# A change to a kernel

A Trainium2 kernel in Tile for eight cores. Each change is traced through the code before it is run; then its result is given, and at the end why.

## The inputs

From the reference program:

~~~python
D_MODEL = 1024
BATCH = 1
SEQ = 256
DEPTH = 1
GRID_W = 64
DA_HEADS = 4
DA_HEAD_DIM = 64
DA_V_DIM = 2 * DA_HEAD_DIM
DA_WIDTH = DA_HEADS * DA_V_DIM
Q_BLOCK = 128
ROPE_THETA = 10000.0
NA_HEADS = 8
NA_HEAD_DIM = 64
NA_WIDTH = NA_HEADS * NA_HEAD_DIM
NA_KH_MAX = 8
NA_KW = 16
N_BRANCHES = 2
IN_COLS = 3 * DA_WIDTH + 3 * NA_WIDTH + N_BRANCHES * D_MODEL
IN_SPLITS = (DA_WIDTH, 2 * DA_WIDTH, 3 * DA_WIDTH,
             3 * DA_WIDTH + NA_WIDTH, 3 * DA_WIDTH + 2 * NA_WIDTH,
             3 * DA_WIDTH + 3 * NA_WIDTH)
N_EXPERTS = 32
TOP_K = 4
D_EXPERT = 1024
SWIGLU_ALPHA = 1.702
SWIGLU_LIMIT = 7.0
MOE_BLOCK = 256
LN_EPS = 1e-5
RMS_EPS = 1e-5
DEEPNORM_ALPHA = (2 * DEPTH) ** 0.25
DEEPNORM_BETA = (8 * DEPTH) ** -0.25
kernel_name = "hybrid_diffattn_natten_moe_deepnorm"
~~~

The reference program's inputs, by name, type and shape, before any split over the cores:

~~~text
x: bfloat16 [1, 256, 1024]
w_in: bfloat16 [1, 1024, 5120]
b_in: bfloat16 [1, 5120]
lambda_q1: bfloat16 [1, 64]
lambda_k1: bfloat16 [1, 64]
lambda_q2: bfloat16 [1, 64]
lambda_k2: bfloat16 [1, 64]
subln_g: bfloat16 [1, 128]
rpb: bfloat16 [1, 8, 15, 31]
w_branch_da: bfloat16 [1, 512, 1024]
w_branch_na: bfloat16 [1, 512, 1024]
w_out: bfloat16 [1, 1024, 1024]
ln1_g: bfloat16 [1, 1024]
ln1_b: bfloat16 [1, 1024]
w_router: bfloat16 [1, 1024, 32]
b_router: bfloat16 [1, 32]
w_mlp1: bfloat16 [1, 32, 1024, 2048]
b_mlp1: bfloat16 [1, 32, 2048]
w_mlp2: bfloat16 [1, 32, 1024, 1024]
b_mlp2: bfloat16 [1, 32, 1024]
ln2_g: bfloat16 [1, 1024]
ln2_b: bfloat16 [1, 1024]
~~~

## The kernel

This version passes the check below. Parts that the changes do not touch are left out, as marked.

~~~python
import numpy as np
import concourse.bass as bass
from concourse import mybir
BF = mybir.dt.bfloat16
F32 = mybir.dt.float32
ALU = mybir.AluOpType
ACT = mybir.ActivationFunctionType
AX = mybir.AxisListType
ALL8 = ("core_a", "core_b", "hbm")
GROUPS = [list(range(8))]
ALPHA = float(2.0 ** 0.25)
LAM_INIT = 0.2
EPS = 1e-5
PIECES = ((0, 512), (512, 768), (768, 1024))
BIG = 512.0
def input_shard_spec():
    return {
        "rpb": (None, ALL8, None, None),
        "w_branch_da": (None, None, ALL8),
        "w_branch_na": (None, None, ALL8),
        "w_out": (None, None, ALL8),
        "w_mlp1": (None, ALL8, None, None),
        "b_mlp1": (None, ALL8, None),
        "w_mlp2": (None, ALL8, None, None),
        "b_mlp2": (None, ALL8, None),
    }
def _consts():
    import ml_dtypes
    P = 128
# ... lines 30 to 32 left out
    cos = np.tile(np.cos(ang), (4, 1))
    sin = np.tile(np.sin(ang), (4, 1))
# ... lines 35 to 39 left out
    mask = np.concatenate([np.tile(mask[m::2].reshape(32, 32, 2).transpose(0, 2, 1).reshape(32, 64)[::-1], (4, 1)) for m in range(2)], axis=1)
    parts = dict(cos=cos, sin=sin, mask=mask)
    offs, o = {}, 0
    for n, a in parts.items():
        offs[n] = (o, o + a.shape[1])
        o += a.shape[1]
    return np.concatenate(list(parts.values()), axis=1).astype(ml_dtypes.bfloat16), offs
def kernel(tc, ins, outs):
    nc = tc.nc
    out = outs[0]
    P = 128
    const_np, offs = _consts()
    const_dram = nc.inline_tensor(const_np, name="kconst")
    ps_ = nc.sync.partition_id()
    pa_ = nc.scalar.partition_id()
    pv_ = nc.vector.partition_id()
    pv4 = nc.snap(pv_ * 4, engines=[mybir.EngineType.DVE])
    pv128 = nc.snap(pv_ * 128, engines=[mybir.EngineType.DVE])
    pp_ = nc.gpsimd.partition_id()
    import contextlib
    with contextlib.ExitStack() as stack:
        cp = stack.enter_context(tc.sbuf_pool(name="cp", bufs=1))
        w1p = stack.enter_context(tc.sbuf_pool(name="w1p", bufs=1))
        w2p = stack.enter_context(tc.sbuf_pool(name="w2p", bufs=1))
        ap_ = stack.enter_context(tc.sbuf_pool(name="ap", bufs=1))
        tp = stack.enter_context(tc.sbuf_pool(name="tp", bufs=10))
        sp = stack.enter_context(tc.sbuf_pool(name="sp", bufs=2))
        psp = stack.enter_context(tc.psum_pool(name="psp", bufs=8))
        def psum(dt=F32, name="ps"):
            n = 512 if dt == F32 else 1024
            return psp.tile([P, n], dt, name=name, tag="ps")
        def order_after(d, first, reason):
            tc.add_manual_dep(d.ins, first.ins.name, mybir.DependencyInfo(mybir.DependencyClass.NoSync, mybir.DependencyReason.DATA), reason=reason)
            return d
        x_sb = cp.tile([P, 2, 1024], BF, name="x_sb", tag="tA")
        x = ins["x"]
        nc.sync.dma_start(out=x_sb[:], in_=x[0].rearrange("(p c) d -> p c d", c=2))
        const = cp.tile([P, const_np.shape[1]], BF, name="const")
        ident = cp.tile([P, 128], BF, name="ident")
        iof = cp.tile([P, 128], BF, name="iof")
        dif = cp.tile([P, 128], F32, name="dif")
        nc.gpsimd.iota(dif[:], pattern=[[-1, 128]], base=0, channel_multiplier=1, allow_small_or_imprecise_dtypes=True)
        dfl = cp.tile([P, 128], F32, name="dfl")
        nc.gpsimd.iota(dfl[:], pattern=[[-32, 4], [1, 32]], base=-31, channel_multiplier=1, allow_small_or_imprecise_dtypes=True)
        nc.gpsimd.iota(iof[:], pattern=[[1, 128]], base=0, channel_multiplier=0, allow_small_or_imprecise_dtypes=True)
        nc.vector.tensor_scalar(out=ident[:], in0=dif[:], scalar1=0.0, scalar2=None, op0=ALU.is_equal)
        perm = cp.tile([P, 128], BF, name="perm")
        dv = dif[:].rearrange("p (b h f) -> p b h f", b=2, h=2)
# ... lines 88 to 90 left out
        flip = cp.tile([P, 128], BF, name="flip")
        nc.vector.tensor_scalar(out=flip[:], in0=dfl[:], scalar1=0.0, scalar2=None, op0=ALU.is_equal)
        lst = cp.tile([P, 128], BF, name="lst")
        nc.vector.tensor_scalar(out=lst[:], in0=dif[:], scalar1=0.0, scalar2=None, op0=ALU.is_lt)
        bits = cp.tile([1, 4], F32, name="bits")
        for i in range(4):
            nc.vector.memset(bits[:, i:i + 1], float(1 << i))
        warm = cp.tile([1, 1], F32, name="warm")
        nc.vector.memset(warm[:], 0.0)
        nc.scalar.activation(warm[:], warm[:], ACT.Exp)
        def cst(n):
            a, b = offs[n]
            return const[:, a:b]
        w_in = ins["w_in"]
        wda = cp.tile([P, 8, 3, 128], BF, name="wda", tag="tB")
        wna = cp.tile([P, 8, 3, 64], BF, name="wna", tag="tE")
        wgt = cp.tile([P, 8, 2, 128], BF, name="wgt", tag="tC")
# ... lines 108 to 111 left out
        for s in range(3):
            nc.sync.dma_start(out=wda[:, :, s, :], in_=da_v[:, :, s, bass.ds(h_s, 1), :].rearrange("p j h c -> p j (h c)"))
        for s in range(3):
            nc.sync.dma_start(out=wna[:, :, s, :], in_=na_v[:, :, s, bass.ds(ps_, 1), :].rearrange("p j h c -> p j (h c)"))
        for s in range(2):
            nc.sync.dma_start(out=wgt[:, :, s, :], in_=g_v[:, :, s, bass.ds(ps_, 1), :].rearrange("p j h c -> p j (h c)"))
        b_in = ins["b_in"]
        h_a = pa_ // 2
        b40 = cp.tile([40, 128], BF, name="b40")
        nc.scalar.dma_start(out=b40[:], in_=b_in[0].rearrange("(h c) -> h c", c=128))
        b80 = cp.tile([80, 64], BF, name="b80")
        nc.scalar.dma_start(out=b80[:], in_=b_in[0].rearrange("(h c) -> h c", c=64))
        bv = cp.tile([1, 192], BF, name="bv")
        nc.scalar.dma_start(out=bv[:, 0:128], in_=b_in[0, 1024:1536].rearrange("(h c) -> h c", c=128)[bass.ds(h_a, 1), :])
        nc.scalar.dma_start(out=bv[:, 128:192], in_=b_in[0, 2560:3072].rearrange("(h c) -> h c", c=64)[bass.ds(pa_, 1), :])
        nc.scalar.dma_start(out=const[:], in_=const_dram[:, :])
        rpb = ins["rpb"]
        toep = cp.tile([P, 4, 66], BF, name="toep")
        for r in range(4):
            src = bass.AP(tensor=rpb[0, 0, 0, 0:1].tensor, offset=(7 - r) * 31 + 14 - 62, ap=[[2, 32], [31, 4], [1, 65]])
            nc.scalar.dma_start(out=toep[32 * r:32 * r + 32, :, 0:65], in_=src)
        lamt = cp.tile([1, 4, 64], BF, name="lamt")
        for i, n in enumerate(["lambda_q1", "lambda_q2", "lambda_k1", "lambda_k2"]):
            nc.gpsimd.dma_start(out=lamt[:, i, :], in_=ins[n][0:1, :])
        subg = cp.tile([P, 1], BF, name="subg")
        nc.gpsimd.dma_start(out=subg[:], in_=ins["subln_g"][0, :].rearrange("(p o) -> p o", o=1))
        wbda = cp.tile([64, 4, 2, 128], BF, name="wbda")
        nc.sync.dma_start(out=wbda[:], in_=ins["w_branch_da"][0].rearrange("(h q s) c -> q h s c", q=64, s=2))
        wbna = cp.tile([P, 4, 128], BF, name="wbna")
        nc.sync.dma_start(out=wbna[:], in_=ins["w_branch_na"][0].rearrange("(p s) c -> p s c", s=4))
        wo = cp.tile([P, 8, 128], BF, name="wo")
        nc.sync.dma_start(out=wo[:], in_=ins["w_out"][0].rearrange("(p s) c -> p s c", s=8))
        wr = cp.tile([P, 8, 32], BF, name="wr")
        nc.gpsimd.dma_start(out=wr[:], in_=ins["w_router"][0].rearrange("(j p) c -> p j c", p=P))
        gb = cp.tile([16, 128], BF, name="gb")
        nc.gpsimd.dma_start(out=gb[0:8, :], in_=ins["ln1_g"][0].rearrange("(j p) -> j p", p=P))
        nc.gpsimd.dma_start(out=gb[8:16, :], in_=ins["ln1_b"][0].rearrange("(j p) -> j p", p=P))
        brt = cp.tile([P, 32], BF, name="brt")
        nc.gpsimd.dma_start(out=brt[:], in_=bass_bcast(ins["b_router"][0:1, :], P))
        b1 = cp.tile([4, 2048], BF, name="b1")
        nc.gpsimd.dma_start(out=b1[:], in_=ins["b_mlp1"][0])
        b2 = cp.tile([4, 1024], BF, name="b2")
        nc.gpsimd.dma_start(out=b2[:], in_=ins["b_mlp2"][0])
        g2s = cp.tile([4, 2, 256], BF, name="g2s")
        for i, n in enumerate(["ln2_g", "ln2_b"]):
            nc.gpsimd.dma_start(out=g2s[:, i, :], in_=ins[n][0].rearrange("(q f) -> q f", q=4))
        W1, W2 = ins["w_mlp1"], ins["w_mlp2"]
        NW1, NW2 = 19, 8
        w1b = [w1p.tile([P, 2048], BF, name=f"w1b{i}") for i in range(NW1)]
        w2b = [w2p.tile([P, 2, 1024], BF, name=f"w2b{i}") for i in range(NW2)]
        w1o = [[], [], [], []]
        w2o = [[], [], [], []]
        for e in range(4):
            for j in range(8):
                if e * 8 + j < NW1:
                    w1o[e] += [(1, e, j, 0, 1024), (1, e, j, 1024, 2048)]
                else:
                    w1o[e] += [(1, e, j, 0, 2048)]
            if e == 2:
                w2o[e] += [(2, e, i, 0, 1024) for i in range(4)]
            elif e < 2:
                w2o[e] += [(2, e, i, h, h + 512) for i in range(4) for h in (0, 512)]
            else:
                w2o[e] += [(2, e, i, a, b) for a, b in PIECES for i in range(4)]
        order = w1o[0] + w2o[0] + w1o[1] + w2o[1] + w1o[2] + w1o[3] + w2o[2] + w2o[3]
        early = 48 + 2 * (NW1 - 16)
        def slot_of(l):
            return (1, (l[1] * 8 + l[2]) % NW1) if l[0] == 1 else (2, (l[1] * 4 + l[2]) % NW2)
        def w1t(e, j):
            return w1b[(e * 8 + j) % NW1]
        def w2t(e, m):
            return w2b[(e * 4 + m // 2) % NW2][:, m % 2]
        def load(k, e, j, a, b):
            if k == 1:
                return nc.sync.dma_start(out=w1t(e, j)[:, a:b], in_=W1[0, e, j * P:(j + 1) * P, a:b])
            return nc.sync.dma_start(
                out=w2b[(e * 4 + j) % NW2][:, :, a:b],
                in_=W2[0, e, j * 2 * P:(j + 1) * 2 * P, a:b].rearrange("(m p) c -> p m c", p=P))
        flow = []
        for l in order[:early]:
# ... lines 192 to 194 left out
            back, i = size, len(flow) - 2
            while i >= 0 and back + flow[i][1] <= 5:
                back += flow[i][1]
                i -= 1
            if i >= 0:
                tc.add_manual_dep(d.ins, flow[i][0].ins.name, mybir.DependencyInfo(mybir.DependencyClass.Sync, mybir.DependencyReason.DATA), reason="bounded queue")
        ones = cp.tile([P, 128], BF, name="ones")
        nc.vector.memset(ones[:], 1.0)
        epsr = cp.tile([1, 132], F32, name="epsr")
# ... lines 204 to 206 left out
        nhalf = cp.tile([P, 2], F32, name="nhalf")
        nc.vector.memset(nhalf[:], -0.5)
        xT = cp.tile([P, 8, 256], BF, name="xT", tag="tD")
        for c in range(2):
            pt = psum(BF, "xtp")
            for j in range(8):
                nc.tensor.transpose(pt[:, j * 128:(j + 1) * 128], x_sb[:, c, j * 128:(j + 1) * 128], ident[:])
            v = pt[:].rearrange("p (j t) -> p j t", j=8)
            nc.vector.tensor_copy(xT[:, 0:4, c * P:(c + 1) * P], v[:, 0:4, :])
            nc.scalar.copy(xT[:, 4:8, c * P:(c + 1) * P], v[:, 4:8, :])
        xs = cp.tile([P, 256], F32, name="xs")
        xs_i = nc.vector.tensor_scalar(out=xs[:], in0=xT[:, bass.ds(pv_, 1), :].rearrange("p o t -> p (o t)"), scalar1=ALPHA, scalar2=None, op0=ALU.mult)
        pbt = psum(BF, "pbt")
        nc.tensor.transpose(pbt[:, 0:40], b40[:], ident[0:40, 0:40])
        nc.tensor.transpose(pbt[0:64, 64:144], b80[:], ident[0:80, 0:80])
        ball = cp.tile([P, 40], F32, name="ball")
        nc.vector.tensor_copy(ball[:], pbt[:, 0:40])
        ball64 = cp.tile([64, 80], F32, name="ball64")
        nc.vector.tensor_copy(ball64[:], pbt[0:64, 64:144])
        bcol = cp.tile([P, 6], F32, name="bcol")
# ... lines 227 to 233 left out
        bias_na = cp.tile([P, 2, 256], BF, name="bias_na")
# ... lines 235 to 245 left out
        qk = tp.tile([P, 2, 256], BF, name="qk", tag="t1k")
# ... lines 247 to 250 left out
        t1 = tp.tile([P, 2, 256], BF, name="t1", tag="t1k")
        nc.vector.tensor_tensor(out=t1[:], in0=qk[:], in1=cst("cos").unsqueeze(1).to_broadcast([P, 2, 256]), op=ALU.mult)
        t2 = tp.tile([P, 2, 256], BF, name="t2", tag="t1k")
        nc.vector.tensor_tensor(out=t2[:], in0=psr[:].rearrange("p (s t) -> p s t", s=2), in1=cst("sin").unsqueeze(1).to_broadcast([P, 2, 256]), op=ALU.mult)
        kr = tp.tile([P, 256], BF, name="kr", tag="t1k")
        nc.vector.tensor_tensor(out=kr[:], in0=t1[:, 1, :], in1=t2[:, 1, :], op=ALU.add)
        qr = tp.tile([P, 128], BF, name="qr", tag="t1k")
# ... lines 258 to 266 left out
        v_sb = cp.tile([P, 2, 192], BF, name="v_sb")
# ... lines 268 to 272 left out
        qn = cp.tile([64, 2, 256], BF, name="qn")
        nc.vector.tensor_scalar(out=qn[:, 0, :], in0=psn[0:64, 0:256], scalar1=bcol[0:64, 2:3], scalar2=0.125, op0=ALU.add, op1=ALU.mult)
        nc.scalar.activation(qn[:, 1, :], psn[0:64, 256:512], ACT.Identity, bias=bcol[0:64, 3:4])
        lprod = tp.tile([1, 2, 64], F32, name="lprod", tag="t1k")
        nc.vector.tensor_tensor(out=lprod[:], in0=lamt[:, 0:2, :], in1=lamt[:, 2:4, :], op=ALU.mult)
        lsum = cp.tile([1, 2], F32, name="lsum")
        nc.vector.tensor_reduce(out=lsum[:], in_=lprod[:], axis=AX.X, op=ALU.add)
        lexp = cp.tile([1, 2], F32, name="lexp")
        nc.scalar.activation(lexp[:], lsum[:], ACT.Exp)
        nlam1 = cp.tile([1, 1], F32, name="nlam1")
# ... lines 283 to 285 left out
        neglam = cp.tile([P, 1], F32, name="neglam")
        nc.vector.tensor_copy(neglam[:], plam[:, 0:1])
        sg02 = cp.tile([P, 1], F32, name="sg02")
        nc.vector.tensor_scalar(out=sg02[:], in0=subg[:], scalar1=(1.0 - LAM_INIT) * 128.0 ** 0.5, scalar2=None, op0=ALU.mult)
        ss = [psum(name="ss0"), psum(name="ss1")]
        mx = cp.tile([P, 2], F32, name="mx")
        nmx = cp.tile([P, 2], F32, name="nmx")
        sums = cp.tile([P, 2], F32, name="sums")
        pp = tp.tile([P, 2, 256], BF, name="pp", tag="t1k")
# ... lines 295 to 300 left out
        nmax = cp.tile([P, 2], F32, name="nmax")
        nneg = cp.tile([P, 2], F32, name="nneg")
        nsum = cp.tile([P, 2], F32, name="nsum")
        pn = tp.tile([P, 2, 256], BF, name="pn", tag="t1k")
# ... lines 305 to 316 left out
        bgh = cp.tile([P, 2], F32, name="bgh")
        nc.vector.tensor_scalar(out=bgh[:], in0=bcol[:, 4:6], scalar1=0.5, scalar2=None, op0=ALU.mult)
        gth = cp.tile([P, 2, 256], F32, name="gth")
        for s in range(2):
            nc.scalar.activation(gth[:, s, :], psg[:, s * 256:(s + 1) * 256], ACT.Tanh, bias=bgh[:, s:s + 1], scale=0.5)
        rs = cp.tile([P, 2], F32, name="rs")
        nc.vector.reciprocal(rs[:], sums[:])
        rl = cp.tile([P, 1], F32, name="rl")
        nc.vector.tensor_tensor(out=rl[:], in0=rs[:, 1:2], in1=neglam[:], op=ALU.mult)
        wa = tp.tile([P, 256], BF, name="wa", tag="t1k")
        nc.vector.tensor_scalar(out=wa[:], in0=pp[:, 0, :], scalar1=rs[:, 0:1], scalar2=None, op0=ALU.mult)
        ww = tp.tile([P, 256], BF, name="ww", tag="t1k")
        nc.vector.scalar_tensor_tensor(out=ww[:], in0=pp[:, 1, :], scalar=rl[:], in1=wa[:], op0=ALU.mult, op1=ALU.add)
        nrec = cp.tile([P, 2], F32, name="nrec")
        nc.vector.reciprocal(nrec[:], nsum[:])
        pnn = tp.tile([P, 2, 256], BF, name="pnn", tag="t1k")
# ... lines 333 to 335 left out
        for k in range(2):
            nc.tensor.transpose(pwt[:, k * 128:(k + 1) * 128], ww[:, k * 128:(k + 1) * 128], ident[:])
        wT = tp.tile([P, 2, 128], BF, name="wT", tag="t1k")
        nc.vector.tensor_copy(wT[:].rearrange("p k q -> p (k q)"), pwt[:, 0:256])
# ... lines 340 to 343 left out
        for k in range(2):
            for m in range(2):
                nc.tensor.transpose(pnt[:, k * 256 + m * 128:k * 256 + (m + 1) * 128], pnn[:, m, k * 128:(k + 1) * 128], ident[:])
        pT = tp.tile([P, 2, 256], BF, name="pT", tag="t1k")
        nc.vector.tensor_copy(pT[:].rearrange("p k q -> p (k q)"), pnt[:, 0:512])
# ... lines 349 to 351 left out
        nbT = tp.tile([64, 256], BF, name="nbT", tag="t1k")
        nc.scalar.copy(nbT[:], psnb[0:64, 0:256])
        sq = tp.tile([P, 128], F32, name="sq", tag="t1k")
        ssq = cp.tile([P, 1], F32, name="ssq")
        nc.scalar.activation(sq[:], pso[:, 0:128], ACT.Square, accum_out=ssq[:])
        rr = cp.tile([P, 1], F32, name="rr")
        msq = cp.tile([P, 1], F32, name="msq")
        nc.vector.tensor_scalar(out=msq[:], in0=ssq[:], scalar1=128.0 * EPS, scalar2=None, op0=ALU.add)
        nc.gpsimd.tensor_tensor(out=rr[:], in0=msq[:], in1=nhalf[:, 0:1], op=ALU.pow)
        oa = tp.tile([P, 128], BF, name="oa", tag="t1k")
        nc.vector.tensor_scalar(out=oa[:], in0=pso[:, 0:128], scalar1=rr[:], scalar2=None, op0=ALU.mult)
        pat = psum(BF, "pat")
        nc.tensor.transpose(pat[:, 0:128], oa[:], ident[:])
        aT = cp.tile([P, 128], BF, name="aT")
        nc.vector.tensor_scalar(out=aT[:], in0=pat[:, 0:128], scalar1=sg02[:], scalar2=None, op0=ALU.mult)
        aall = cp.tile([64, 2, 8, 128], BF, name="aall")
        nball = cp.tile([P, 4, 256], BF, name="nball", tag="tA")
        with tc.collective(replica_groups=GROUPS, shared_outs=[aall[:], nball[:]], sems=2) as cc:
            inc1 = cc.remote_dma_broadcast_einops(aall[:], aT[:], remote_sem=cc.sems[0], repeat="R (q s) f -> S q s R f", sizes=dict(s=2))
            inc2 = cc.remote_dma_broadcast_einops(nball[:], nbT[:], remote_sem=cc.sems[1], repeat="R (q s) f -> S (R q) s f", sizes=dict(s=4))
            cc.wait_inc(cc.sems[0], inc1, acquire=[aall[:]])
            cc.wait_inc(cc.sems[1], inc2, acquire=[nball[:]])
        late = {}
        def consts_late():
            pgb = psum(BF, "pgb")
            nc.tensor.transpose(pgb[:, 0:16], gb[:], ident[0:16, 0:16])
            gbc = cp.tile([P, 2, 8], F32, name="gbc")
            nc.vector.tensor_copy(gbc[:].rearrange("p a j -> p (a j)"), pgb[:, 0:16])
            gw = cp.tile([P, 8, 2, 32], BF, name="gw")
# ... lines 381 to 385 left out
            cgb = cp.tile([P, 2, 32], F32, name="cgb")
            nc.vector.tensor_copy(cgb[:, 0, :], pcg[:, 0:32])
            nc.vector.tensor_tensor(out=cgb[:, 1, :], in0=pcg[:, 32:64], in1=brt[:], op=ALU.add)
            gws = cp.tile([P, 32], F32, name="gws")
            nc.vector.tensor_copy(gws[:], gw[:, bass.ds(pv_, 1), 0, :].rearrange("p o k -> p (o k)"))
            blk4 = cp.tile([P, 32], F32, name="blk4")
            order_after(nc.vector.tensor_reduce(out=blk4[:], in_=ident[:].rearrange("p (b k) -> p b k", k=4), axis=AX.X, op=ALU.add), mg_i, "after the merge")
            bdf = cp.tile([P, 128], F32, name="bdf")
            nc.vector.tensor_scalar(out=bdf[:].rearrange("p (b k) -> p b k", k=4), in0=blk4[:].unsqueeze(2).to_broadcast([P, 32, 4]), scalar1=0.25, scalar2=None, op0=ALU.mult)
            sel = cp.tile([16, 2, 128], BF, name="sel")
            for i in range(2):
                order_after(nc.vector.tensor_copy(sel[:, i, :], ident[0:16, bass.ds(pv_ + 8 * i, 1)].to_broadcast([16, 128])), mg_i, "after the merge")
            sel4 = cp.tile([4, 128], BF, name="sel4")
            order_after(nc.vector.tensor_copy(sel4[:].rearrange("k (a q) -> k a q", q=4), ident[0:4, 0:4].unsqueeze(1).to_broadcast([4, 32, 4])), mg_i, "after the merge")
            pgs = psum(name="pgs")
            for i in range(2):
                nc.tensor.matmul(pgs[:, i * 128:(i + 1) * 128], sel[:, i, :], gb[:], start=True, stop=True)
            pg2 = psum(name="pg2")
            nc.tensor.matmul(pg2[:], sel4[:], g2s[:].rearrange("q i f -> q (i f)"), start=True, stop=True)
            gbsA = cp.tile([P, 2, 128], F32, name="gbsA")
            nc.vector.tensor_scalar(out=gbsA[:], in0=pgs[:, 0:256].rearrange("p (i f) -> p i f", i=2), scalar1=ALPHA, scalar2=None, op0=ALU.mult)
            g2 = cp.tile([P, 2, 256], BF, name="g2")
            nc.scalar.copy(g2[:].rearrange("p i f -> p (i f)"), pg2[:])
            oneh = cp.tile([4, 4, 128], BF, name="oneh")
            order_after(nc.vector.tensor_copy(oneh[:], ident[0:4, 0:4].unsqueeze(2).to_broadcast([4, 4, 128])), mg_i, "after the merge")
            late.update(gbc=gbc, cgb=cgb, gws=gws, bdf=bdf, oneh=oneh, gbsA=gbsA, g2=g2)
        psy = psum(name="psy")
        for h in range(4):
            for s in range(2):
                nc.tensor.matmul(psy[:, 0:256], wbda[:, h, s, :], aall[:, s, 2 * h:2 * h + 2, :].rearrange("p r t -> p (r t)"), start=(h == 0 and s == 0), stop=(h == 3 and s == 1))
        for s in range(4):
            nc.tensor.matmul(psy[:, 256:512], wbna[:, s, :], nball[:, s, :], start=(s == 0), stop=(s == 3))
        ma = tp.tile([P, 256], F32, name="ma", tag="t1k")
        nc.vector.scalar_tensor_tensor(out=ma[:], in0=gth[:, 0, :], scalar=1.0, in1=psy[:, 0:256], op0=ALU.add, op1=ALU.mult)
        mb_ = tp.tile([P, 256], F32, name="mb_", tag="t1k")
        nc.vector.scalar_tensor_tensor(out=mb_[:], in0=gth[:, 1, :], scalar=1.0, in1=psy[:, 256:512], op0=ALU.add, op1=ALU.mult)
        mg = tp.tile([P, 256], BF, name="mg", tag="t1k")
        mg_i = nc.vector.tensor_tensor(out=mg[:], in0=ma[:], in1=mb_[:], op=ALU.add)
        mall = cp.tile([P, 8, 256], BF, name="mall", tag="tB")
        with tc.collective(replica_groups=GROUPS, shared_outs=[mall[:]], sems=1) as cc:
            inc = cc.remote_dma_broadcast_einops(mall[:], mg[:], remote_sem=cc.sems[0], repeat="R (q s) f -> S (R q) s f", sizes=dict(s=8))
            consts_late()
            cc.wait_inc(cc.sems[0], inc, acquire=[mall[:]])
        gbc, cgb, gws, bdf, oneh, gbsA, g2 = (late[n] for n in ("gbc", "cgb", "gws", "bdf", "oneh", "gbsA", "g2"))
        psz = psum(name="psz")
        for j in range(8):
            nc.tensor.matmul(psz[:, 0:256], wo[:, j, :], mall[:, j, :], start=(j == 0), stop=(j == 7))
        zT = tp.tile([P, 256], F32, name="zT", tag="t1k")
        nc.vector.scalar_tensor_tensor(out=zT[:], in0=psz[:, 0:256], scalar=0.5, in1=xs[:], op0=ALU.mult, op1=ALU.add)
        zTb = tp.tile([P, 256], BF, name="zTb", tag="t1k")
        nc.scalar.copy(zTb[:], zT[:])
        psl = psum(name="psl")
        for c in range(2):
            nc.tensor.matmul(psl[:, c * 32:(c + 1) * 32], zT[:, c * P:(c + 1) * P], gws[:], start=True, stop=True)
        pzt = psum(BF, "pzt")
        for c in range(2):
            nc.tensor.transpose(pzt[:, c * 128:(c + 1) * 128], zTb[:, c * P:(c + 1) * P], ident[:])
        zb = cp.tile([P, 2, 128], BF, name="zb")
        nc.scalar.copy(zb[:].rearrange("p c k -> p (c k)"), pzt[:, 0:256])
        stl = cp.tile([P, 2, 38], F32, name="stl")
        nc.vector.tensor_copy(stl[:, :, 0:32], psl[:, 0:64].rearrange("p (c k) -> p c k", c=2))
        for c in range(2):
            nc.vector.bn_stats(out=stl[:, c, 32:38], in_=pzt[:, c * 128:(c + 1) * 128])
        stall = cp.tile([P, 8, 76], F32, name="stall", tag="tE")
        zall = cp.tile([P, 8, 256], BF, name="zall", tag="tA")
        with tc.collective(replica_groups=GROUPS, shared_outs=[stall[:], zall[:]], sems=2) as cc:
            inc1 = cc.remote_dma_broadcast_einops(stall[:], stl[:].rearrange("p c k -> p (c k)"), remote_sem=cc.sems[0], repeat="R p f -> S p R f")
            inc2 = cc.remote_dma_broadcast_einops(zall[:], zb[:].rearrange("p c k -> p (c k)"), remote_sem=cc.sems[1], repeat="R p f -> S p R f")
            cc.wait_inc(cc.sems[0], inc1, acquire=[stall[:]])
            cc.wait_inc(cc.sems[1], inc2, acquire=[zall[:]])
        mv = cp.tile([P, 2, 2], F32, name="mv")
        st6 = tp.tile([P, 2, 48], F32, name="st6", tag="t1k")
        nc.vector.tensor_copy(st6[:].rearrange("p c (r k) -> p c r k", k=6), stall[:].rearrange("p r (c k) -> p c r k", c=2)[:, :, :, 32:38])
        for c in range(2):
            nc.vector.bn_aggr(out=mv[:, c, :], in_=st6[:, c, :])
        rstd = cp.tile([P, 2], F32, name="rstd")
        vare = cp.tile([P, 2], F32, name="vare")
        nc.vector.tensor_scalar(out=vare[:], in0=mv[:, :, 1], scalar1=EPS, scalar2=None, op0=ALU.add)
        nc.gpsimd.tensor_tensor(out=rstd[:], in0=vare[:], in1=nhalf[:], op=ALU.pow)
        nmu = cp.tile([P, 2], F32, name="nmu")
        nc.vector.tensor_scalar(out=nmu[:], in0=mv[:, :, 0], scalar1=-1.0, scalar2=None, op0=ALU.mult)
        nmr = cp.tile([P, 2], F32, name="nmr")
        nc.vector.tensor_tensor(out=nmr[:], in0=nmu[:], in1=rstd[:], op=ALU.mult)
        xh = cp.tile([P, 2, 8, 128], BF, name="xh", tag="tC")
        for c in range(2):
            nc.scalar.activation(xh[:, c], zall[:].rearrange("p r (c k) -> p c r k", c=2)[:, c], ACT.Identity, bias=nmr[:, c:c + 1], scale=rstd[:, c:c + 1])
        lraw = tp.tile([P, 2, 32], F32, name="lraw", tag="t1k")
        nc.vector.tensor_reduce(out=lraw[:], in_=stall[:].rearrange("p r (c k) -> p c k r", c=2)[:, :, 0:32, :], axis=AX.X, op=ALU.add)
        lg = tp.tile([P, 2, 32], F32, name="lg", tag="t1k")
        lg2 = cp.tile([P, 2, 32], F32, name="lg2")
        top8 = cp.tile([P, 2, 8], F32, name="top8")
        mk4 = cp.tile([P, 2, 4], BF, name="mk4")
# ... lines 478 to 485 left out
        nm4 = cp.tile([P, 2, 4], BF, name="nm4")
# ... lines 487 to 491 left out
        nc.tensor.matmul(ppos[:, 8:12], ones[:], mk4[:, 1, :], start=False, stop=False)
        nc.tensor.matmul(ppos[:, 0:8], ident[:], nm4[:].rearrange("p c e -> p (c e)"), start=False, stop=True)
        pos = cp.tile([P, 8], BF, name="pos")
        nc.vector.tensor_copy(pos[:], ppos[:, 0:8])
        S = cp.tile([P, 2, 4, 128], BF, name="S")
        def select(p):
            nc.vector.tensor_tensor(
                out=S[:].rearrange("p c e s -> p (c e) s"),
                in0=iof[:].unsqueeze(1).to_broadcast([P, 8, 128]),
                in1=p[:].unsqueeze(2).to_broadcast([P, 8, 128]),
                op=ALU.is_equal,
            )
        select(pos)
        cnt4 = cp.tile([1, 4], F32, name="cnt4")
        nc.vector.tensor_copy(cnt4[:], ppos[0:1, 8:12])
        cs = cp.tile([1, 4], F32, name="cs")
        big = cp.tile([1, 4], F32, name="big")
# ... lines 509 to 511 left out
        flag = cp.tile([1, 1], mybir.dt.int32, name="flag")
        nc.vector.tensor_tensor(out=flag[:], in0=cs[:, 0:1], in1=cs[:, 2:3], op=ALU.max)
        xg = cp.tile([P, 8, 4, 128], BF, name="xg", tag="tB")
        def gather():
            for j in range(8):
                pxg = psum(name="pxg")
                for c in range(2):
                    nc.tensor.matmul(pxg[:], xh[:, c, j, :], S[:, c].rearrange("p e s -> p (e s)"), start=(c == 0), stop=(c == 1))
                dst = xg[:, j].rearrange("p e s -> p (e s)")
                if j % 2 == 0:
                    nc.vector.tensor_scalar(out=dst, in0=pxg[:], scalar1=gbc[:, 0, j:j + 1], scalar2=gbc[:, 1, j:j + 1], op0=ALU.mult, op1=ALU.add)
                else:
                    nc.scalar.activation(dst, pxg[:], ACT.Identity, bias=gbc[:, 1, j:j + 1], scale=gbc[:, 0, j:j + 1])
        gather()
        gt4 = cp.tile([P, 2, 4], BF, name="gt4")
        g4T = cp.tile([4, 256], BF, name="g4T")
        xres = cp.tile([P, 2, 1024], BF, name="xres", tag="tD")
        def gating():
            ntop = cp.tile([P, 2], F32, name="ntop")
            nc.vector.tensor_scalar(out=ntop[:], in0=top8[:, :, 0], scalar1=-1.0, scalar2=None, op0=ALU.mult)
            ex = ap_.tile([P, 2, 32], F32, name="ex", tag="ex")
            gu = ap_.tile([P, 2, 32], F32, name="gu", tag="gu")
            gsum = cp.tile([P, 2], F32, name="gsum")
# ... lines 535 to 537 left out
            grec = cp.tile([P, 2], F32, name="grec")
            nc.vector.reciprocal(grec[:], gsum[:])
            for c in range(2):
                nc.vector.tensor_scalar(out=gt4[:, c, :], in0=gu[:, c, bass.ds(pv4, 4)], scalar1=grec[:, c:c + 1], scalar2=None, op0=ALU.mult)
            nc.gpsimd.memset(xres[:], 0.0)
            xsl = ap_.tile([P, 2, 128], F32, name="xsl", tag="xsl")
            for c in range(2):
                nc.vector.tensor_scalar(out=xsl[:, c, :], in0=zb[:, c, :], scalar1=nmu[:, c:c + 1], scalar2=rstd[:, c:c + 1], op0=ALU.add, op1=ALU.mult)
            nc.vector.tensor_tensor(out=xsl[:], in0=xsl[:], in1=gbsA[:, 0, :].unsqueeze(1).to_broadcast([P, 2, 128]), op=ALU.mult)
            nc.vector.tensor_tensor(out=xres[:, :, bass.ds(pv128, 128)], in0=xsl[:], in1=gbsA[:, 1, :].unsqueeze(1).to_broadcast([P, 2, 128]), op=ALU.add)
            pg4 = psum(BF, "pg4")
            for c in range(2):
                nc.tensor.transpose(pg4[0:4, c * 128:(c + 1) * 128], gt4[:, c, :], ident[:])
            nc.scalar.copy(g4T[:], pg4[0:4, 0:256])
        gating()
        SG = cp.tile([P, 2, 4, 128], BF, name="SG")
        def gate_select():
            nc.vector.tensor_tensor(
                out=SG[:].rearrange("p c e s -> p (c e) s"),
                in0=S[:].rearrange("p c e s -> p (c e) s"),
                in1=gt4[:].rearrange("p c e -> p (c e)").unsqueeze(2).to_broadcast([P, 8, 128]),
                op=ALU.mult,
            )
        gate_select()
        part = cp.tile([P, 2, 1024], BF, name="part")
        def moe(caps, base):
            blocks, place = [], {}
            for e in range(4):
                if blocks and caps[e] == 64 and blocks[-1] == [e - 1] and caps[e - 1] == 64:
                    blocks[-1].append(e)
                else:
                    blocks.append([e])
                place[e] = len(blocks) - 1, 64 * (len(blocks[-1]) - 1)
            rows = [sum(caps[e] for e in b) for b in blocks]
            held = {}
            todo = list(order)
            for l in todo[:early]:
                held[slot_of(l)] = l[:3]
                if base:
                    load(*l)
            todo = todo[early:]
            done = set()
            chain = []
            def refill(k, e):
                done.update((k, e, j) for j in range(8))
                while todo:
                    l = todo[0]
                    slot = slot_of(l)
                    if held[slot] not in done and held[slot] != l[:3]:
                        return
                    held[slot] = l[:3]
                    d = load(*todo.pop(0))
                    if chain:
                        tc.add_manual_dep(d.ins, chain[-1].ins.name, mybir.DependencyInfo(mybir.DependencyClass.NoSync, mybir.DependencyReason.DATA), reason="stream order")
                    chain.append(d)
            if base:
                pb = cp.tile([P, 8], BF, name="pb")
                nc.vector.tensor_scalar(out=pb[:], in0=pos[:], scalar1=-float(base), scalar2=None, op0=ALU.add)
                select(pb)
                gather()
                gate_select()
            SGT = ap_.tile([P, 4, 256], BF, name="SGT", tag="SGT")
            ysb = ap_.tile([P, 4, 1024], BF, name="ysb", tag="ysb")
            acc = part if base else xres
            pouts, hps, actT, ybs = {}, {}, {}, {}
            def gated():
                for b, es in enumerate(blocks):
                    psg_ = psum(BF, "psg_")
                    for e in es:
                        p0 = place[e][1]
                        for c in range(2):
                            nc.tensor.transpose(psg_[p0:p0 + caps[e], c * 128:(c + 1) * 128], SG[:, c, e, 0:caps[e]], ident[:])
                    nc.scalar.copy(SGT[0:rows[b], b, :], psg_[0:rows[b], 0:256])
            regions = [(0, 0, 512, 0, 0), (1, 0, 512, 1, 0)]
            regions += [(c, a, b, k, c * 256) for k, (a, b) in ((2, PIECES[1]), (3, PIECES[2])) for c in range(2)]
            opened = set()
            def into(k, o, n, lhsT, rhs, last=False):
                mm = nc.tensor.matmul(pouts[k][:, o:o + n], lhsT, rhs, start=k not in opened, stop=last)
                opened.add(k)
                return mm
            def out_start():
                for k in range(4):
                    pouts[k] = psum(name="po")
                for c, a, b, k, o in regions:
                    if k == 0:
                        into(k, o, b - a, ident[:], acc[:, c, a:b])
                    if not base:
                        into(k, o, b - a, g4T[:, c * 128:(c + 1) * 128], b2[:, a:b])
            def out_add(blk, piece=None, after=None):
                rs = [r for r in regions if piece is None or PIECES[piece] == (r[1], r[2])]
                for n, (c, a, b, k, o) in enumerate(rs):
                    last = piece is not None and (k < 2 or c == 1)
                    mm = into(k, o, b - a, SGT[0:rows[blk], blk, c * 128:(c + 1) * 128], ysb[0:rows[blk], blk, a:b], last)
                    if after is not None and n == 0:
                        tc.add_manual_dep(mm.ins, after.ins.name, mybir.DependencyInfo(mybir.DependencyClass.NoSync, mybir.DependencyReason.DATA), reason="last products first")
            def last_mm(i, ms):
                a, b = PIECES[i]
                C, p0 = caps[3], place[3][1]
                if i not in ybs:
                    ybs[i] = psum(name="yb")
                for m in ms:
                    mm = nc.tensor.matmul(ybs[i][p0:p0 + C, 0:b - a], actT[3][:, m, 0:C], w2t(3, m)[:, a:b], start=(m == 0), stop=(m == 7))
                return mm
            def last_out(i):
                a, b = PIECES[i]
                C = caps[3]
                blk, p0 = place[3]
                nc.scalar.mul(ysb[p0:p0 + C, blk, a:b], ybs[i][p0:p0 + C, 0:b - a], 0.5)
            def last_add(i, after=None):
                out_add(place[3][0], i, after)
                if i == 0:
                    nc.scalar.copy(part[:, 0, 0:512], pouts[0][:])
                    nc.vector.tensor_tensor(out=part[:, 1, 0:512], in0=pouts[1][:], in1=acc[:, 1, 0:512], op=ALU.add)
                else:
                    a, b = PIECES[i]
                    nc.vector.tensor_tensor(out=part[:, :, a:b], in0=pouts[1 + i][:].rearrange("p (c f) -> p c f", c=2), in1=acc[:, :, a:b], op=ALU.add)
            def mlp1_mm(e, j, m, gl):
                C = caps[e]
                mb = 256 // C
                o = ((m % mb) * 2 + gl) * C
                dst = hps[e][m // mb][:, o:o + C]
                if j < 0:
                    lhs = b1[:].rearrange("e (i t) -> e t i", t=2)[:, gl, m * 128:(m + 1) * 128]
                    nc.tensor.matmul(dst, lhs, oneh[:, e, 0:C], start=(m % mb == 0 and gl == 0), stop=False)
                else:
                    lhs = w1t(e, j)[:].rearrange("p (i t) -> p t i", t=2)[:, gl, m * 128:(m + 1) * 128]
                    nc.tensor.matmul(dst, lhs, xg[:, j, e, 0:C], start=False, stop=(j == 7 and m % mb == mb - 1 and gl == 1))
            def mlp1a(e):
                actT[e] = sp.tile([P, 8, 128], BF, name="actT", tag="actT")
                hps[e] = [psum(name="hp") for _ in range(8 * caps[e] // 256)]
                for j in range(-1, 4):
                    for m in range(8):
                        for gl in range(2):
                            mlp1_mm(e, j, m, gl)
            def mlp1b(e):
                C = caps[e]
                mb = 256 // C
                for b in range(8 // mb):
# ... lines 676 to 682 left out
                    gl = sp.tile([P, mb, C], BF, name="gl", tag="gl")
                    nc.vector.tensor_scalar(out=gl[:], in0=hv[:, 0], scalar1=7.0, scalar2=None, op0=ALU.min)
                    th = sp.tile([P, mb, C], BF, name="th", tag="th")
                    nc.scalar.activation(th[:], gl[:], ACT.Tanh, scale=0.851)
                    ln = sp.tile([P, mb, C], BF, name="ln", tag="ln")
                    nc.vector.tensor_scalar(out=ln[:], in0=hv[:, 1], scalar1=7.0, scalar2=-7.0, op0=ALU.min, op1=ALU.max)
                    tt = sp.tile([P, mb, C], BF, name="tt", tag="tt")
                    nc.vector.scalar_tensor_tensor(out=tt[:], in0=th[:], scalar=1.0, in1=gl[:], op0=ALU.add, op1=ALU.mult)
                    nc.vector.scalar_tensor_tensor(out=actT[e][:, mb * b:mb * (b + 1), 0:C], in0=ln[:], scalar=1.0, in1=tt[:], op0=ALU.add, op1=ALU.mult)
            def mlp2_mm(e, hf, ms):
                C = caps[e]
                blk, p0 = place[e]
                if e not in ybs:
                    ybs[e] = [psum(name="yb") for _ in range(2)]
                for m in ms:
                    nc.tensor.matmul(ybs[e][hf][p0:p0 + C, :], actT[e][:, m, 0:C], w2t(e, m)[:, hf * 512:(hf + 1) * 512], start=(m == 0), stop=(m == 7))
            def mlp2_out(e, hf):
                C = caps[e]
                blk, p0 = place[e]
                src, dst = ybs[e][hf][p0:p0 + C, :], ysb[p0:p0 + C, blk, hf * 512:(hf + 1) * 512]
                if hf == 0:
                    nc.scalar.mul(dst, src, 0.5)
                else:
                    nc.vector.tensor_scalar(out=dst, in0=src, scalar1=0.5, scalar2=None, op0=ALU.mult)
            def mlp2(e):
                for m in range(8):
                    for hf in range(2):
                        mlp2_mm(e, hf, (m,))
                for hf in range(2):
                    mlp2_out(e, hf)
                refill(2, e)
# ... lines 714 to 730 left out
            ybs.clear()
            last_mm(0, range(8))
            last_out(0)
            last_mm(1, range(4))
            last_add(0)
            last_mm(1, range(4, 8))
            last_out(1)
            tail = last_mm(2, range(8))
            last_add(1, tail)
            last_out(2)
            last_add(2)
            refill(2, 3)
        which = nc.values_load(flag[0:1, 0:1], min_val=0, max_val=16)
        for arm in tc.Switch(which, 17):
            if arm < 16:
                moe([128 if arm >> e & 1 else 64 for e in range(4)], 0)
            else:
                moe([128] * 4, 0)
                moe([128] * 4, 128)
        yr = cp.tile([P, 8, 256], BF, name="yr", tag="tC")
        with tc.collective(replica_groups=GROUPS, shared_outs=[yr[:]], sems=1) as cc:
            inc = cc.remote_dma_broadcast_einops(
                yr[:], part[:], remote_sem=cc.sems[0],
                rearrange="R (S a) c (q f) -> S (a c q) R f", sizes=dict(a=16, q=4))
            cc.wait_inc(cc.sems[0], inc, acquire=[yr[:]])
        py = psum(name="py")
        for r in range(8):
            nc.tensor.matmul(py[:, 0:256], ident[:], yr[:, r, :], start=(r == 0), stop=(r == 7))
        st2 = cp.tile([P, 6], F32, name="st2")
        nc.vector.bn_stats(out=st2[:], in_=py[:, 0:256])
        stm = cp.tile([P, 2], F32, name="stm")
        nc.vector.bn_aggr(out=stm[:], in_=st2[:])
        nc.vector.scalar_tensor_tensor(out=stm[:, 1:2], in0=stm[:, 0:1], scalar=stm[:, 0:1], in1=stm[:, 1:2], op0=ALU.mult, op1=ALU.add)
        pst = psum(name="pst")
        nc.tensor.matmul(pst[:, 0:2], epsr[:, 0:128], epsr[:, 128:130], start=True, stop=False)
        nc.tensor.matmul(pst[:, 0:2], bdf[:], stm[:], start=False, stop=True)
        mv2 = cp.tile([P, 2], F32, name="mv2")
        nc.vector.tensor_copy(mv2[:], pst[:, 0:2])
        ve2 = cp.tile([P, 1], F32, name="ve2")
        nmu2 = cp.tile([P, 1], F32, name="nmu2")
        nc.vector.tensor_scalar(out=nmu2[:], in0=pst[:, 0:1], scalar1=-1.0, scalar2=None, op0=ALU.mult)
        vi = nc.vector.scalar_tensor_tensor(out=ve2[:], in0=mv2[:, 0:1], scalar=nmu2[:], in1=mv2[:, 1:2], op0=ALU.mult, op1=ALU.add)
        rs2 = cp.tile([P, 1], F32, name="rs2")
        nc.gpsimd.tensor_tensor(out=rs2[:], in0=ve2[:], in1=nhalf[:, 0:1], op=ALU.pow)
        o2 = tp.tile([P, 256], F32, name="o2", tag="t1k")
        oi = nc.vector.scalar_tensor_tensor(out=o2[:], in0=py[:, 0:256], scalar=mv2[:, 0:1], in1=g2[:, 0, :], op0=ALU.subtract, op1=ALU.mult)
        tc.add_manual_dep(oi.ins, vi.ins.name, mybir.DependencyInfo(mybir.DependencyClass.NoSync, mybir.DependencyReason.DATA), reason="variance first")
        o3 = tp.tile([P, 256], BF, name="o3", tag="t1k")
        nc.vector.scalar_tensor_tensor(out=o3[:], in0=o2[:], scalar=rs2[:], in1=g2[:, 1, :], op0=ALU.mult, op1=ALU.add)
        oall = cp.tile([P, 8, 256], BF, name="oall", tag="tD")
        ov = out[0].rearrange("(r h t) (q f) -> h (t q) r f", r=8, h=2, q=4)
        with tc.collective(replica_groups=GROUPS, shared_outs=[oall[:]], sems=2) as cc:
            incs = [cc.remote_dma_broadcast_einops(oall[64 * h:64 * h + 64], o3[64 * h:64 * h + 64, :], remote_sem=cc.sems[h], repeat="R p f -> S p R f") for h in range(2)]
            for h in range(2):
                cc.wait_inc(cc.sems[h], incs[h], acquire=[oall[64 * h:64 * h + 64]])
        for h in range(2):
            (nc.sync if h == 0 else nc.scalar).dma_start(out=ov[h], in_=oall[64 * h:64 * h + 64])
def bass_bcast(ap, n):
    return ap.to_broadcast([n, ap.shape[1]])
~~~

## The check

Each version is built for the chip and then run in the instruction-level simulator with its race detector on. The run must end, and the outputs must be finite and agree with the reference within bounds. A version can fail by a data race, a semaphore race, a deadlock, NaN or inf, wrong values, a read of memory that it has not written, or a refusal by the build. The simulator fills memory that was never written with NaN and refuses most reads of bytes that still belong to an earlier tile. Tile gives a tile its slot at its first write; tiles of one tag take their slots in the order in which the code first writes them, while other ready work may be reordered; a deadlock over slots is found when the kernel is built.

## Change 1, to the kernel above

~~~diff
--- before.py
+++ after.py
@@ -154,7 +154,7 @@
         nc.gpsimd.dma_start(out=b2[:], in_=ins["b_mlp2"][0])
         g2s = cp.tile([4, 2, 256], BF, name="g2s")
         for i, n in enumerate(["ln2_g", "ln2_b"]):
-            nc.gpsimd.dma_start(out=g2s[:, i, :], in_=ins[n][0].rearrange("(q f) -> q f", q=4))
+            nc.gpsimd.dma_start(out=g2s[:, i, :].rearrange("q (h f) -> q h f", h=2), in_=ins[n][0].rearrange("(h q f) -> q h f", h=2, q=4))
         W1, W2 = ins["w_mlp1"], ins["w_mlp2"]
         NW1, NW2 = 19, 8
         w1b = [w1p.tile([P, 2048], BF, name=f"w1b{i}") for i in range(NW1)]
@@ -559,7 +559,11 @@
                 op=ALU.mult,
             )
         gate_select()
-        part = cp.tile([P, 2, 1024], BF, name="part")
+        parts = [cp.tile([P, 2, 512], BF, name=f"part{h}") for h in range(2)]
+        def partv(c, a, b):
+            return parts[a // 512][:, c, a % 512:a % 512 + b - a]
+        def xresv(c, a, b):
+            return xres[:, c, a:b]
         def moe(caps, base):
             blocks, place = [], {}
             for e in range(4):
@@ -598,7 +602,7 @@
                 gate_select()
             SGT = ap_.tile([P, 4, 256], BF, name="SGT", tag="SGT")
             ysb = ap_.tile([P, 4, 1024], BF, name="ysb", tag="ysb")
-            acc = part if base else xres
+            acc = partv if base else xresv
             pouts, hps, actT, ybs = {}, {}, {}, {}
             def gated():
                 for b, es in enumerate(blocks):
@@ -619,8 +623,8 @@
                 for k in range(4):
                     pouts[k] = psum(name="po")
                 for c, a, b, k, o in regions:
-                    if k == 0:
-                        into(k, o, b - a, ident[:], acc[:, c, a:b])
+                    if k == 0 or k > 1 and c == 1:
+                        into(k, o, b - a, ident[:], acc(c, a, b))
                     if not base:
                         into(k, o, b - a, g4T[:, c * 128:(c + 1) * 128], b2[:, a:b])
             def out_add(blk, piece=None, after=None):
@@ -645,12 +649,13 @@
                 nc.scalar.mul(ysb[p0:p0 + C, blk, a:b], ybs[i][p0:p0 + C, 0:b - a], 0.5)
             def last_add(i, after=None):
                 out_add(place[3][0], i, after)
+                a, b = PIECES[i]
                 if i == 0:
-                    nc.scalar.copy(part[:, 0, 0:512], pouts[0][:])
-                    nc.vector.tensor_tensor(out=part[:, 1, 0:512], in0=pouts[1][:], in1=acc[:, 1, 0:512], op=ALU.add)
+                    nc.scalar.copy(partv(0, a, b), pouts[0][:])
+                    nc.vector.tensor_tensor(out=partv(1, a, b), in0=pouts[1][:], in1=acc(1, a, b), op=ALU.add)
                 else:
-                    a, b = PIECES[i]
-                    nc.vector.tensor_tensor(out=part[:, :, a:b], in0=pouts[1 + i][:].rearrange("p (c f) -> p c f", c=2), in1=acc[:, :, a:b], op=ALU.add)
+                    nc.vector.tensor_tensor(out=partv(0, a, b), in0=pouts[1 + i][:, 0:256], in1=acc(0, a, b), op=ALU.add)
+                    nc.scalar.copy(partv(1, a, b), pouts[1 + i][:, 256:512])
             def mlp1_mm(e, j, m, gl):
                 C = caps[e]
                 mb = 256 // C
@@ -747,19 +752,22 @@
             else:
                 moe([128] * 4, 0)
                 moe([128] * 4, 128)
-        yr = cp.tile([P, 8, 256], BF, name="yr", tag="tC")
-        with tc.collective(replica_groups=GROUPS, shared_outs=[yr[:]], sems=1) as cc:
-            inc = cc.remote_dma_broadcast_einops(
-                yr[:], part[:], remote_sem=cc.sems[0],
-                rearrange="R (S a) c (q f) -> S (a c q) R f", sizes=dict(a=16, q=4))
-            cc.wait_inc(cc.sems[0], inc, acquire=[yr[:]])
+        yr = cp.tile([P, 2, 8, 128], BF, name="yr", tag="tC")
         py = psum(name="py")
-        for r in range(8):
-            nc.tensor.matmul(py[:, 0:256], ident[:], yr[:, r, :], start=(r == 0), stop=(r == 7))
-        st2 = cp.tile([P, 6], F32, name="st2")
-        nc.vector.bn_stats(out=st2[:], in_=py[:, 0:256])
+        st2 = cp.tile([P, 2, 6], F32, name="st2")
+        with tc.collective(replica_groups=GROUPS, shared_outs=[yr[:]], sems=2) as cc:
+            incs = [cc.remote_dma_broadcast_einops(
+                yr[:, h], parts[h][:], remote_sem=cc.sems[h],
+                rearrange="R (S a) c (q f) -> S (a c q) R f", sizes=dict(a=16, q=4)) for h in range(2)]
+            for h in range(2):
+                cc.wait_inc(cc.sems[h], incs[h], acquire=[yr[:, h]])
+        for h in range(2):
+            o = py[:, h * 128:(h + 1) * 128]
+            for r in range(8):
+                nc.tensor.matmul(o, ident[:], yr[:, h, r, :], start=(r == 0), stop=(r == 7))
+            nc.vector.bn_stats(out=st2[:, h, :], in_=o)
         stm = cp.tile([P, 2], F32, name="stm")
-        nc.vector.bn_aggr(out=stm[:], in_=st2[:])
+        nc.vector.bn_aggr(out=stm[:], in_=st2[:].rearrange("p h k -> p (h k)"))
         nc.vector.scalar_tensor_tensor(out=stm[:, 1:2], in0=stm[:, 0:1], scalar=stm[:, 0:1], in1=stm[:, 1:2], op0=ALU.mult, op1=ALU.add)
         pst = psum(name="pst")
         nc.tensor.matmul(pst[:, 0:2], epsr[:, 0:128], epsr[:, 128:130], start=True, stop=False)
@@ -775,15 +783,16 @@
         o2 = tp.tile([P, 256], F32, name="o2", tag="t1k")
         oi = nc.vector.scalar_tensor_tensor(out=o2[:], in0=py[:, 0:256], scalar=mv2[:, 0:1], in1=g2[:, 0, :], op0=ALU.subtract, op1=ALU.mult)
         tc.add_manual_dep(oi.ins, vi.ins.name, mybir.DependencyInfo(mybir.DependencyClass.NoSync, mybir.DependencyReason.DATA), reason="variance first")
-        o3 = tp.tile([P, 256], BF, name="o3", tag="t1k")
-        nc.vector.scalar_tensor_tensor(out=o3[:], in0=o2[:], scalar=rs2[:], in1=g2[:, 1, :], op0=ALU.mult, op1=ALU.add)
-        oall = cp.tile([P, 8, 256], BF, name="oall", tag="tD")
-        ov = out[0].rearrange("(r h t) (q f) -> h (t q) r f", r=8, h=2, q=4)
+        o3 = tp.tile([P, 2, 128], BF, name="o3", tag="t1k")
+        for h in range(2):
+            nc.vector.scalar_tensor_tensor(out=o3[:, h, :], in0=o2[:, h * 128:(h + 1) * 128], scalar=rs2[:], in1=g2[:, 1, h * 128:(h + 1) * 128], op0=ALU.mult, op1=ALU.add)
+        oall = cp.tile([P, 2, 8, 128], BF, name="oall", tag="tD")
+        ov = out[0].rearrange("(p v) (h g) -> h p v g", v=2, h=2)
         with tc.collective(replica_groups=GROUPS, shared_outs=[oall[:]], sems=2) as cc:
-            incs = [cc.remote_dma_broadcast_einops(oall[64 * h:64 * h + 64], o3[64 * h:64 * h + 64, :], remote_sem=cc.sems[h], repeat="R p f -> S p R f") for h in range(2)]
+            incs = [cc.remote_dma_broadcast_einops(oall[:, h], o3[:, h, :], remote_sem=cc.sems[h], repeat="R (u w) f -> S (R u) w f", sizes=dict(w=8)) for h in range(2)]
             for h in range(2):
-                cc.wait_inc(cc.sems[h], incs[h], acquire=[oall[64 * h:64 * h + 64]])
+                cc.wait_inc(cc.sems[h], incs[h], acquire=[oall[:, h]])
         for h in range(2):
-            (nc.sync if h == 0 else nc.scalar).dma_start(out=ov[h], in_=oall[64 * h:64 * h + 64])
+            (nc.sync if h == 0 else nc.scalar).dma_start(out=ov[h], in_=oall[:, h].rearrange("p (v q) f -> p v (q f)", v=2))
 def bass_bcast(ap, n):
     return ap.to_broadcast([n, ap.shape[1]])
~~~

### Trace

1. The diff, hunk by hunk.
 - g2s load: the DRAM view of `ln2_g`/`ln2_b` becomes "(h q f) -> q h f", and the SBUF side [4, 2, 128] per i.
 - `part` [P,2,1024] becomes `parts[0..1]` [P,2,512] in `cp`, with accessors `partv` and `xresv`; `acc` becomes a function.
 - `out_start`: an extra identity matmul for k 2 and 3 at c == 1, in PSUM tiles `pouts[2]`, `pouts[3]`.
 - `last_add`: pieces 1 and 2 split between VectorE (c=0) and ScalarE (c=1).
 - Combine: `yr` [P,2,8,128] tag tC, two semaphores, `py` in two column halves, `st2` [P,2,6].
 - Output: `o3` [P,2,128] tag t1k, `oall` [P,2,8,128] tag tD, new column-split `ov`, new "repeat" string.

2. Accessor arithmetic. `parts[a // 512][:, c, a % 512:a % 512 + b - a]` gives: (0,512) to parts[0] 0:512; (512,768) to parts[1] 0:256; (768,1024) to parts[1] 256:512. The pieces tile both buffers exactly, for c = 0 and 1. `parts` carries the names part0 and part1, as `w1b` makes distinct tiles from distinct names in a bufs=1 pool. Space: 2048 + 2048 bytes replace 4096; `st2` grows by 24 bytes.

3. Is the residual added exactly once? The regions are (0,0,512,k0,o0), (1,0,512,k1,o0), (0,512,768,k2,o0), (1,512,768,k2,o256), then the same pair for k3.
 - k0: identity in PSUM, then `nc.scalar.copy`. Once.
 - k1: no identity; VectorE adds `acc(1, a, b)`. Once.
 - k2/k3, c=0: no identity; VectorE adds `acc(0, a, b)` to columns 0:256. Once.
 - k2/k3, c=1: identity into columns 256:512, then a ScalarE copy. Once.
 `b2` enters every region when base is 0 and none when base is 128, as before.

4. Do the start flags survive the extra matmul? With base = 0, k2: c=0 `g4T` matmul is first, start=True, clearing the bank's bits; c=1 identity has start=False on 256:512, whose bits are clear, so it overwrites; then `g4T` accumulates. With base = 128, k2: c=0 issues nothing, c=1 identity gets start=True at columns 256:512. The first `out_add` at c=0 has start=False on 0:256. The Trainium skill's PSUM page states that a first matmul clears the bits of the whole 2 KiB bank and that a later one overwrites where the bit is clear, so columns 0:256 are overwritten, not added to stale data. c=1 then accumulates on the identity. Both are right. `last` stays at c == 1, the final region of each bank.

5. Slot order in the second `moe` of arm 16. Formerly only po0 was written in `out_start`; now po0, po2, po3 are, and po1 waits for the first `out_add`. Could eight banks run out? With base = 0 and the same caps [128]*4 all four are opened in `out_start` and the sequence after it is the same, so at each point the live set is at most that one; at po1's first write at most seven others are live in program order, and any dead tile before it depends only on earlier code. No cycle.

6. Two engines on one PSUM bank in `last_add`: VectorE reads `pouts[1 + i][:, 0:256]`, ScalarE reads 256:512. Unordered, that would be a collision, since reads against reads count. Both go through one Tile tensor, and Tile serializes any same-bank pair of engines within a tensor. It closes there. Outputs are disjoint rows c of `parts[1]`. In base = 128 the VectorE input and output are the same bytes of `partv(0, a, b)`, elementwise at equal addresses; the PE's earlier reads of `partv(1, …)` are ordered by tile dependencies before ScalarE overwrites them, and also feed the very sum copied.
 Other users of `part` or indexed `acc`: `last_add` and the combine are converted. Lines 714 to 730 are omitted and described as untouched; nothing rests on them.

7. Combine send. Source [128,2,512], "R (S a) c (q f) -> S (a c q) R f", a=16, q=4: S=8, f=128; destination 16·2·4 = 128 partitions, R=8, f=128, which equals `yr[:, h]`. c stride 512 = 4·128, so (c q) is still one run of step 128, as formerly it was of step 256. Partition p = 8a + 4c + q of core S holds token 2(16S+a)+c, columns 512h + 128q + f. First: p=0, h=0 gives columns 0..127; middle: q=2, h=1 gives 768..895; last: q=3, h=1 gives 896..1023.
 `yr` is 2·8·128·2 = 4096 bytes, as `xh` and `wgt` in tC. `xh`'s last reader is `gather` inside the arms, before the collective.

8. Semaphores: `cc.sems[h]` is incremented only by broadcast h and waited with `incs[h]`, acquiring `yr[:, h]`. Could a wait be met by the other half's increments? Each half has its own semaphore, so no. Matmuls on `yr[:, h, r, :]` follow the acquire of those bytes, both halves together covering the tile.

9. `py`: h=0 runs r=0 start … r=7 stop on 0:128; h=1 starts on 128:256 and clears the bank's bits. The h=0 group has no matmul left; only bits, not data, are cleared, so the later read `py[:, 0:256]` is sound. Could h=1 start in the middle of h=0? `bn_stats` of half 0 reads the same bank from VectorE after r=7, and bank-level dependencies put h=1's write after it. That also removes a PE/VectorE collision.

10. Statistics: two 128-element groups, 6 values each; `bn_aggr` on 12 contiguous values matches the form `st6` uses with 48. Equal counts give mean and variance of 256 elements. `bdf` averages blocks of four partitions, which are the four q of one token. Right.

11. Scale and shift: g2s[q, i, 128h+f] = ln2[512h+128q+f]; `sel4` copies row p mod 4 to partition p, and p mod 4 = q. So `g2` column 128h+f matches `py` column 128h+f. The destination [4,2,128] and source [4,2,128] agree, and dim 0 alone carries partitions.

12. Output. `o3[:, h, :]` is [128,128]; "R (u w) f -> S (R u) w f", w=8: u=16, destination partition 16R+u, slot w. Since p = 8a+4c+q, u=a and w=4c+q. This is the string used for `mall` with s=8, now into the slice `oall[:, h]` of shape [128,8,128]. Then "p (v q) f -> p v (q f)" gives v=c and 512 contiguous elements; `ov[h]` is [128,2,512] with row 2p+v. First: p=0,v=0 is row 0; middle: p=64, v=1 is row 129 = core 4, a=0, c=1; last: p=127, v=1 is row 255. All right.
 Both `o3` halves are written by VectorE from SBUF operands before their sends. `oall` is 4096 bytes in tD, after the last reads of `xres`. The two DRAM stores write disjoint columns, and each reads bytes acquired through its own semaphore.

13. Weighing: no fault was found. The riskiest new access is the `out_add` write to `pouts[2][:, 0:256]` without a start in the base = 128 pass; it is closed by the whole-bank clear of the c=1 identity. A smaller doubt is how the broadcast builder takes free-dim slices as source and destination; the shapes and strides give it nothing new to refuse. The forecast is a pass.

Verdict before the run: it passes the check (chance of passing: 90 in 100).

### Result

The version passed the check.

## Why change 1 passed

A near version deadlocked:

~~~text
concourse.bass_interp.DeadlockException: Deadlock detected!
Tile part_757 (needed by I-1590, InstTensorTensor from kernel.py::657) is waiting for a slot of tag 'part' (without tag= or offset=, a tile's tag is its name) of pool 'cp' (bufs=1); all of that tag's slots are held by part_756.
If the tiles on a line above must be live at the same time, raise bufs= for their tag or give some of them another tag.
Core 0, ins I-1591, InstTensorCopy from kernel.py::658 deadlocked waiting for instruction I-1590, InstTensorTensor from kernel.py::657 to complete in instruction I-1591
[cut]
~~~

From that version to this one:

~~~diff
--- before.py
+++ after.py
@@ -560,5 +560,5 @@
             )
         gate_select()
-        parts = [cp.tile([P, 2, 512], BF, name="part") for _ in range(2)]
+        parts = [cp.tile([P, 2, 512], BF, name=f"part{h}") for h in range(2)]
         def partv(c, a, b):
             return parts[a // 512][:, c, a % 512:a % 512 + b - a]
~~~

The likeliest break was the split of `part` itself: two tiles that must be live together in `cp`, a pool opened with `bufs=1`. The line that keeps it right is `name=f"part{h}"`. The message gives the rule: without `tag=` or `offset=`, a tile's tag is its name, and a tag has `bufs` slots. Two names therefore mean two tags with one slot each.

In the near version both tiles were named "part". `last_add(0)` first writes `parts[0]`; `last_add(1)` first writes `parts[1]` through `nc.vector.tensor_tensor(out=partv(0, a, b), ...)`. The message names `part_757`, needed by I-1590, an InstTensorTensor, waiting while `part_756` holds the only slot. Counted from the hunk that starts at new line 649, lines 657 and 658 are the two instructions of the `else` branch of `last_add`, so these tiles are `parts[1]` and `parts[0]`. `parts[0]` is still read later as the source of the h=0 broadcast, after the Switch, so its slot cannot be released before I-1590, which must itself run inside the arm. I-1591, an InstTensorCopy from line 658, is the following `nc.scalar.copy` and waits behind it.

Tile finds this cycle while building, so nothing of the near version reaches a chip. The old kernel had a single `part` tile and no second claimant. The remapped columns, rows and PSUM groups also agree with the reference in this run.

The trace in hindsight. Step 2 decided it: "distinct tiles from distinct names in a bufs=1 pool" is the property whose loss deadlocked the near version, though the step did not follow the later read that makes sharing fatal.

Step 6 is false in "nothing rests on them", said of lines 714 to 730: step 5's live-bank argument depends on where those lines call `out_start` and `out_add`. Its "at most seven others are live" was thus not counted from printed code.

These numbers recount correctly: 2048 + 2048 bytes, 4096 for `yr` and `oall`, partition 8a+4c+q, rows 0, 129 and 255. The pass settles the slot-order doubt of step 5 for the build, and step 13's doubt about free-dim slices in the broadcasts.

To carry over. When one tile in a `bufs=1` pool is split into several that are live together, check that each gets its own name or tag, and find the last read of the first against the first write of the next.
